# A change to a kernel

A Trainium2 kernel in Tile. Each change is traced through the code before it is run; then its result is given, and at the end why.

## The inputs

From the reference program:

~~~python
D_MODEL = 1024
BATCH = 1
SEQ = 512
DEPTH = 1
POOL_WIDTH = D_MODEL // 2
POOL_WINDOWS = (2, 4, 8, 16)
N_POOL_GROUPS = len(POOL_WINDOWS)
POOL_GROUP = POOL_WIDTH // N_POOL_GROUPS
N_HEADS = 8
HEAD_DIM = 64
ATTN_WIDTH = N_HEADS * HEAD_DIM
MOBA_BLOCK = 256
MOBA_TOPK = 3
Q_CHUNK = 32
D_FF = 4 * D_MODEL
N_BRANCHES = 2
IN_WIDTH = POOL_WIDTH + 3 * ATTN_WIDTH + N_BRANCHES * D_MODEL
EPS = 1e-6
NEG = -1e30
DEPTH_2 = 2
N_MIXERS = 2
N_DIFF_LAYERS = (DEPTH_2 + 1) // 2
N_SWA_LAYERS = DEPTH_2 // 2
DIFF_HEADS = 8
DIFF_HEAD_DIM = D_MODEL // DIFF_HEADS // 2
DIFF_Q_BLOCK = 128
SWA_Q_HEADS = 16
SWA_KV_HEADS = 4
SWA_GROUP = SWA_Q_HEADS // SWA_KV_HEADS
SWA_HEAD_DIM = D_MODEL // SWA_Q_HEADS
WINDOW = 128
SWA_BLOCK = WINDOW
ROPE_DIM = 64
ROPE_THETA = 10000.0
D_FF_2 = 2816
CONV_WIDTH = 3
PLE_DIM = 256
_drawn_inputs = setup_inputs
def setup_inputs(seed=0):
    out = dict(first_inputs(seed))
    for name, value in second_inputs(seed + 1).items():
        if name != "x":
            out[name + "_2"] = value
    return out
def setup_inputs(seed=0):
    import zlib
    import numpy as np
    out = dict(_drawn_inputs(seed))
    spreads = {}
    factors = {'norm_mix_pre': 3.202,
     'b_gate': 25.634,
     'pool_scale': 11.615,
     'norm_mix_post': 11.205,
     'norm_mlp_pre': 17.527,
     'norm_mlp_post': 13.638,
     'ple_norm_2': 52.101,
     'diff_lambda_2': 5.525,
     'diff_subln_2': 9.155,
     'swa_sinks_2': 29.904,
     'ffn_conv_b_2': 14.106,
     'attn_norm_2': 2.691,
     'ffn_norm_2': 5.331}
    for name, (base, spread) in spreads.items():
        noise = np.random.default_rng([zlib.crc32(name.encode()), seed]).standard_normal(out[name].shape)
        drawn = base * np.exp(spread * noise) if base else spread * noise
        out[name] = __import__('jax').numpy.asarray(drawn.astype(out[name].dtype))
    for name, factor in factors.items():
        out[name] = (out[name] * factor).astype(out[name].dtype)
    return out
~~~

## The kernel

This version passes the check below. Parts that the changes do not touch are left out, as marked.

~~~python
import numpy as np
from contextlib import ExitStack
import concourse.bass as bass
import concourse.tile as tile
from concourse import mybir
F32 = mybir.dt.float32
F32R = mybir.dt.float32r
I32 = mybir.dt.int32
AF = mybir.ActivationFunctionType
OP = mybir.AluOpType
AX = mybir.AxisListType
PSUM = bass.MemoryType.PSUM
S = 512
D = 1024
KT = D // 128
NT = S // 128
# ... lines 17 to 21 left out
FT2 = FF2 // 128
# ... lines 23 to 26 left out
class Net:
    def __init__(self, tc, a, out, ctx, stop=None):
        self.tc, self.nc, self.a, self.out, self.ctx, self.stop = tc, tc.nc, a, out, ctx, stop
        pool = lambda *p, **k: ctx.enter_context(tc.tile_pool(*p, **k))
        self.const = pool(name="const", bufs=1)
        self.wp = pool(name="wp", bufs=3)
        self.up = pool(name="up", bufs=1)
        self.hp = pool(name="hp", bufs=1)
        self.ps = pool(name="ps", bufs=1, space=PSUM)
# ... lines 36 to 40 left out
    def mm_ps(self, shape=(128, S)):
        banks = (("mm", 2), ("sc", 2), ("mm", 2), ("sc", 2), ("pv", 1))[:self.wide]
        self.bank = (self.bank + 1) % len(banks)
        tag, bufs = banks[self.bank]
        return self.ps.tile(list(shape), F32, name=tag, tag=tag, bufs=bufs)
    def sc_ps(self, shape=(128, S)):
        return self.ps.tile(list(shape), F32, name="sc", tag="sc", bufs=2)
    def pv_ps(self, shape=(128, S)):
        return self.ps.tile(list(shape), F32, name="pv", tag="pv", bufs=1)
    def st_ps(self, shape=(128, S)):
        return self.ps.tile(list(shape), F32, name="st", tag="st", bufs=1)
    def tr_ps(self, shape=(128, S)):
        return self.ps.tile(list(shape), F32, name="tr", tag="tr", bufs=2)
    def split(self, src, hi, lo, scale=None):
        nc = self.nc
        if scale is None:
            nc.scalar.activation(hi, src, AF.Copy)
            nc.vector.tensor_tensor(lo, src, f32(hi), op=OP.subtract)
        else:
            nc.scalar.activation(hi, src, AF.Copy, scale=scale)
            nc.vector.scalar_tensor_tensor(lo, src, scale, f32(hi), op0=OP.mult, op1=OP.subtract)
    def w_split(self, src, shape, tag="w"):
        nc = self.nc
        hi = self.wp.tile(shape, F32R, name="whi", tag="whi", bufs=4)
        lo = self.wp.tile(shape, F32R, name="wlo", tag="wlo", bufs=4)
        self.turn += 1
        if self.turn % 3 == 0:
            nc.gpsimd.tensor_scalar(hi, src, 1.0, 1.0, op0=OP.mult, op1=OP.mult)
        else:
            nc.scalar.activation(hi, src, AF.Copy)
        nc.vector.tensor_tensor(lo, src, f32(hi), op=OP.subtract)
        return hi, lo
    def stage(self, w, k0, kt, c0, nc_):
        st = self.wp.tile([128, kt, nc_], F32, name="wst", tag="wst", bufs=2)
        self.nc.sync.dma_start(st, w[k0 * 128:(k0 + kt) * 128, c0:c0 + nc_].rearrange("(k p) n -> p k n", p=128))
        return st
    def mm3(self, ps, a, b, first, last):
        nc = self.nc
        (ah, al), (bh, bl) = a, b
        nc.tensor.matmul(ps, ah, bh, start=first, stop=False)
        nc.tensor.matmul(ps, ah, bl, start=False, stop=False)
        nc.tensor.matmul(ps, al, bh, start=False, stop=last)
    def tiles(self, w, k0, kt, cols):
        for i in range(0, len(cols), 2):
            pair = cols[i:i + 2]
            if len(pair) == 2 and pair[1] != pair[0] + 128:
                st = self.wp.tile([128, kt, 256], F32, name="wst", tag="wst", bufs=2)
                for j, c in enumerate(pair):
                    self.nc.sync.dma_start(st[:, :, j * 128:(j + 1) * 128],
                                           w[k0 * 128:(k0 + kt) * 128, c:c + 128].rearrange("(k p) n -> p k n", p=128))
            else:
# ... lines 92 to 105 stand in the diff
            for i, k in enumerate(order):
                if ready and n == 0:
                    yield ready(k)
                for j in range(m):
                    wh, wl = ahead[j]
                    self.mm3(ps[j], (wh[:, k, :], wl[:, k, :]), x[k], i == 0, i == kt - 1)
                    yield 648.0
            ahead = ahead[m:]
# ... lines 114 to 121 stand in the diff
        at, us = zip(*pace)
        state = {"held": None, "end": False}
        def advance():
            if state["held"] is not None:
                if state["held"] not in self.marks:
                    return None
                state["held"] = None
            while True:
                try:
                    r = next(lin)
                except StopIteration:
# ... lines 133 to 150 left out
        for r in att:
# ... lines 152 to 157 left out
                    assert d is not None or r in self.marks, r
                    l += d or 0.0
                continue
            part = min(part + 0.35, 0.9)
            run(float(np.interp(stage + part, at, us)) * 1e3)
        run(1e12)
        assert state["end"]
    def consts(self):
        nc, a, const = self.nc, self.a, self.const
        self.ident = const.tile([128, 128], F32, name="ident")
        ji = const.tile([128, 128], F32, name="ji")
# ... lines 169 to 176 stand in the diff
        for name in ("norm_mix_pre", "norm_mix_post", "norm_mlp_pre", "norm_mlp_post", "attn_norm_2", "ffn_norm_2",
                     "ple_norm_2", "final_norm_2", "b_gate", "pool_scale", "diff_subln_2"):
            src = a[name]
            src = src.rearrange("(r c) -> r c", c=128) if len(src.shape) == 1 else \
                src.rearrange("l (r c) -> (l r) c", c=128)
            self.col[name] = (n, src)
            n += src.shape[0]
# ... lines 184 to 199 stand in the diff
    def late_consts(self):
        nc, a = self.nc, self.a
        with self.tc.tile_pool(name="rt", bufs=1) as rt:
            pos = rt.tile([128, S], I32, name="pos")
            nc.scalar.dma_start(pos, a["positions_2"].to_broadcast([128, S]))
            inv = rt.tile([128, 2], F32, name="inv")
            nc.scalar.dma_start(inv, a["rope_const"])
            ang = rt.tile([128, S], F32, name="ang")
            nc.vector.tensor_copy(ang, pos)
            nc.vector.tensor_scalar(ang, ang, inv[:, 0:1], None, op0=OP.mult)
            self.cos = self.dr.tile([128, S], F32, name="cos")
# ... lines 211 to 213 left out
            c2 = 2 * np.pi - 6.28125
            kk = rt.tile([128, S], F32, name="kk")
            for dst, shift, add in ((self.sin, 0.0, 0.0), (self.cos, 0.25, np.pi / 2)):
                nc.vector.tensor_scalar(kk, ang, 1.0 / (2 * np.pi), shift, op0=OP.mult, op1=OP.add)
                nc.vector.tensor_scalar(kk, kk, magic, None, op0=OP.add)
                nc.vector.tensor_scalar(kk, kk, -magic, None, op0=OP.add)
                r = rt.tile([128, S], F32, name="red", tag="red")
                nc.vector.scalar_tensor_tensor(r, kk, -c1, ang, op0=OP.mult, op1=OP.add)
                nc.vector.scalar_tensor_tensor(r, kk, -c2, r, op0=OP.mult, op1=OP.add)
                nc.vector.tensor_scalar(r, r, float(add), float(np.float32(3.1415925)), op0=OP.add, op1=OP.min)
# ... lines 224 to 229 stand in the diff
        for _ in range(3):
            nc.vector.scalar_tensor_tensor(tmp, y, -0.5, y, op0=OP.mult, op1=OP.mult)
            nc.vector.tensor_tensor(tmp, tmp, x, op=OP.mult)
            nc.vector.scalar_tensor_tensor(y, tmp, 1.5, y, op0=OP.add, op1=OP.mult)
    def col_stats(self, acc, which):
        ps = self.st_ps((128, NT))
        for t in range(NT):
            self.nc.tensor.matmul(ps[:, t:t + 1], acc[:, t * 128:(t + 1) * 128], self.ones[:, which:which + 1],
                                  start=True, stop=True)
        return ps
    def bcast(self, col):
        ps = self.st_ps()
        for t in range(NT):
            self.nc.tensor.transpose(ps[:, t * 128:(t + 1) * 128], col[:, t:t + 1].to_broadcast([128, 128]), self.ident)
# ... lines 244 to 246 left out
    def sq_add(self, src, fast=False):
        nc = self.nc
        if self.acc is None:
            self.acc = self.up.tile([128, S], F32, name="acc", tag="acc", bufs=1)
            nc.scalar.activation(self.acc, src, AF.Square)
        else:
            sq = self.up.tile([128, S], F32, name="sq", tag="sq", bufs=1)
            nc.scalar.activation(sq, src, AF.Square)
            eng = nc.vector if fast else nc.gpsimd
            eng.tensor_tensor(self.acc, self.acc, sq, op=OP.add)
    def rstd(self, wide=True):
        nc = self.nc
        ps = self.col_stats(self.acc, 0)
# ... lines 260 to 262 left out
        nc.vector.tensor_scalar(x, ps, EPS, None, op0=OP.add)
# ... lines 264 to 266 left out
        R = self.up.tile([128, S], F32, name="R", tag="R", bufs=1)
        nc.scalar.activation(R, self.bcast(y), AF.Copy)
        return y, R
    def u_tiles(self):
        self.u = [(self.up.tile([128, S], F32R, name="uh%d" % k, tag="uh%d" % k),
                   self.up.tile([128, S], F32R, name="ul%d" % k, tag="ul%d" % k)) for k in range(KT)]
    def pre(self, n, src, gain, gi, fast=False):
        if n == 0:
            self.sq_start()
            self.u_tiles()
        self.split(src, *self.u[n], scale=self.c(gain, gi * KT + n))
        self.sq_add(src, fast or n == KT - 1)
    def load_x(self):
        nc = self.nc
        x = self.a["x"].rearrange("b (t p) d -> p (b t) d", p=128)
# ... lines 282 to 292 stand in the diff
                    nc.tensor.transpose(ps[:, t * 128:(t + 1) * 128], xt[:, t, n * 128:(n + 1) * 128], self.ident)
                if n % 2:
# ... lines 295 to 307 stand in the diff
            nc.vector.reciprocal(rc, cnt)
            pwst = pb.tile([128, 4, 128], F32, name="pwst")
            nc.sync.dma_start(pwst, self.a["pool_w"].rearrange("l g c d -> c (l g) d"))
            pwh = pb.tile([128, 4, 128], F32R, name="pwh")
            pwl = pb.tile([128, 4, 128], F32R, name="pwl")
            self.split(pwst, pwh, pwl)
            def evac_p(g, ps):
                w = 2 << g
                p = pb.tile([128, 16 + S], F32, name="p", tag="p", bufs=2)
                nc.gpsimd.memset(p[:, :16], 0.0)
                nc.vector.tensor_tensor(p[:, 16:], ps, R, op=OP.mult)
                s = p
                for lvl in range(g + 1):
                    sh = 1 << lvl
                    s2 = pb.tile([128, 16 + S], F32, name="ws", tag="ws", bufs=2)
# ... lines 323 to 325 left out
                y = pb.tile([128, S], F32, name="py", tag="py", bufs=2)
                nc.vector.scalar_tensor_tensor(y[:, w:], s[:, 16 + w:], 1.0 / w, p[:, 16 + w:], op0=OP.mult,
                                               op1=OP.subtract)
                nc.vector.tensor_tensor(y[:, :w], s[:, 16:16 + w], rc[:, :w], op=OP.mult)
                nc.vector.tensor_tensor(y[:, :w], y[:, :w], p[:, 16:16 + w], op=OP.subtract)
                yh = pb.tile([128, S], F32R, name="pyh", tag="pyh", bufs=2)
                yl = pb.tile([128, S], F32R, name="pyl", tag="pyl", bufs=2)
                self.split(y, yh, yl)
                yp = self.pv_ps()
                self.mm3(yp, (pwh[:, g, :], pwl[:, g, :]), (yh, yl), True, True)
                sh_ = pb.tile([128, S], F32R, name="psh%d" % g)
# ... lines 337 to 344 stand in the diff
                nc.scalar.activation(m[n], t, AF.Sigmoid, bias=self.c("b_gate", n))
            self.linear(win, self.u, [2048 + n * 128 for n in range(KT)], evac_g)
            def evac_y(n, ps):
                nc.vector.tensor_tensor(m[n], m[n], ps, op=OP.mult)
            self.linear(self.a["w_branch_pool"][0], ysp, [n * 128 for n in range(KT)], evac_y)
    def v_steps(self, w, c0, Rcol, dst, x):
        st = self.stage(w, 0, KT, c0, 256)
        wt = [self.w_split(st[:, 4 * i:4 * i + 4, :], [128, 4, 256]) for i in range(2)]
        for t in range(NT):
            ps = self.mm_ps((128, 256))
            for k in range(KT):
                wh, wl = wt[k // 4]
                uh, ul = x[k]
                tt = slice(t * 128, (t + 1) * 128)
                self.mm3(ps, (uh[:, tt], ul[:, tt]), (wh[:, k % 4, :], wl[:, k % 4, :]), k == 0, k == KT - 1)
                yield 330.0
            self.split(ps, *dst(t), scale=Rcol[:, t:t + 1])
    def moba(self, win, R, Rcol, P):
# ... lines 363 to 369 left out
        for j in range(2):
            nc.vector.tensor_copy(sel[:, j, :], self.ident[0:2, j:j + 1].to_broadcast([2, 256]))
        V = P.tile([128, NT, 2, 512], F32R, name="V")
        QK = {}
        def lin():
            for half in range(2):
                cc = slice(half * 256, (half + 1) * 256)
                yield from self.v_steps(win, 1536 + half * 256, Rcol, lambda t: (V[:, t, 0, cc], V[:, t, 1, cc]), self.u)
                if half == 0:
# ... lines 379 to 383 left out
            yield from self.linear_steps(win, self.u, [3072 + n * 128 for n in range(3)], self.evac_ga)
        def qk(i):
            def evac(n, ps):
                f = P.tile([128, S], F32, name="qkf%d" % n, tag="qkf%d" % n, bufs=1)
                nc.vector.tensor_tensor(f, ps, R, op=OP.mult)
                hi = P.tile([128, S], F32R, name="qkh%d" % n, tag="qkh%d" % n, bufs=2)
                lo = P.tile([128, S], F32R, name="qkl%d" % n, tag="qkl%d" % n, bufs=2)
                self.split(f, hi, lo, 0.125 if n == 0 else None)
                QK[i, n] = (f, hi, lo)
                if n:
                    km = P.tile([128, 2], F32, name="km", tag="km", bufs=2)
                    nc.gpsimd.memset(km, 0.0)
                    for j in range(2):
                        pp = slice(64 * j, 64 * j + 64)
                        nc.vector.reduce_sum(km[pp, j:j + 1], f[pp, :256], axis=AX.X)
                    QK[i, 2] = km
                    self.marks.add(("qk", i))
            return self.linear_steps(win, self.u, [512 + i * 128, 1024 + i * 128], evac)
# ... lines 402 to 409 left out
        MK, PR, TH = {}, {}, {}
        def scores(h, t):
            i, j = divmod(h, 2)
            pp = slice(64 * j, 64 * j + 64)
            (_, qh, ql), (_, kh, kl) = QK[i, 0], QK[i, 1]
            if t == 0:
# ... lines 416 to 418 left out
                nc.vector.tensor_scalar(si, self.ident, 2.0 ** -(h + 1), None, op0=OP.mult)
                MK["si"] = si
            n = (t + 1) * 128
            qs = slice(t * 128, n)
# ... lines 423 to 429 left out
            st = P.tile([128, 4], F32, name="st", tag="st", bufs=4)
            nc.vector.reduce_max(st[:, 1:2], s, axis=AX.X, negate=True)
            p = P.tile([128, S], F32, name="pr", tag="pr", bufs=3)
            self.exp = nc.scalar.activation(p[:, :n], s, AF.Exp, bias=st[:, 1:2], accum_out=st[:, 2:3])
            nc.vector.reciprocal(st[:, 3:4], st[:, 2:3])
            nc.gpsimd.tensor_scalar(p[:, :n], p[:, :n], st[:, 3:4], 1.0, op0=OP.mult, op1=OP.mult)
            PR[h, t] = p
        def flip(h, t):
# ... lines 438 to 440 left out
            tp = self.tr_ps()
            for b in range(t + 1):
                nc.tensor.transpose(tp[:, b * 128:(b + 1) * 128], p[:, b * 128:(b + 1) * 128], self.ident)
            src = tp[:, :n].rearrange("p (b q) -> p b q", q=128)
            self.split(src, Th[:, t:t + 3 * t + 1:3, :], Tl[:, t:t + 3 * t + 1:3, :])
        def values(h):
            i, j = divmod(h, 2)
            pp = slice(64 * j, 64 * j + 64)
            Th, Tl = TH[h]
            ov = self.pv_ps((64, S))
            hs = slice(h * 64, h * 64 + 64)
# ... lines 452 to 456 left out
            self.split(ov, ah[pp, :], al[pp, :])
# ... lines 458 to 479 left out
    def block1(self):
        nc, tc, a = self.nc, self.tc, self.a
        self.hd = [self.dr.tile([128, S], F32, name="hd%d" % n) for n in range(KT)]
        self.load_x()
        win = a["w_in"][0]
        Rcol, R = self.rstd()
        self.mp = self.h
        self.pool_branch(win, R)
        if self.stop == "pool":
            return self.mp
        with tc.tile_pool(name="b1a", bufs=1) as ba:
# ... lines 491 to 497 left out
            with tc.tile_pool(name="moba", bufs=1) as P:
                self.moba(win, R, Rcol, P)
            if self.stop == "moba":
                return [f32(self.ao[i][0]) for i in range(4)] + [f32(self.ao[i][1]) for i in range(4)]
            with tc.tile_pool(name="b1m", bufs=1) as bm:
                mh = [(bm.tile([128, S], F32R, name="mh%d" % n), bm.tile([128, S], F32R, name="ml%d" % n))
                      for n in range(KT)]
                hr = [bm.tile([128, S], F32, name="hr%d" % n) for n in range(KT)]
                def evac_ya(n, ps):
                    t = self.ga[n]
                    with tc.issue_after(self.exp.ins):
                        nc.scalar.activation(t, t, AF.Sigmoid, bias=self.c("b_gate", KT + n))
                    nc.vector.tensor_tensor(t, t, ps, op=OP.mult)
                    nc.gpsimd.tensor_tensor(t, t, self.mp[n], op=OP.add)
                    self.split(t, *mh[n])
                for n in range(KT):
                    if n >= 3:
                        self.linear(win, self.u, [3072 + n * 128], lambda j, ps: self.evac_ga(n, ps))
                    self.linear(a["w_branch_attn"][0], self.ao, [n * 128], lambda j, ps: evac_ya(n, ps))
                for n in range(KT):
# ... lines 518 to 520 left out
                def evac_o(n, ps):
                    nc.scalar.activation(yt[n], ps, AF.Copy, scale=self.c("norm_mix_post", n))
                    self.sq_add(ps, n == KT - 1)
                self.linear(a["w_out"][0], mh, [n * 128 for n in range(KT)], evac_o)
# ... lines 525 to 527 left out
        with tc.tile_pool(name="mlp", bufs=1) as M:
            self.late_consts()
            _, R = self.rstd()
            y = [M.tile([128, S], F32, name="y%d" % n) for n in range(KT)]
            for g in range(FF1 // 1024):
                at = []
                def evac_up(n, ps):
                    t = M.tile([128, S], F32, name="t", tag="t", bufs=2)
                    nc.vector.scalar_tensor_tensor(t, ps, 0.0, R, op0=OP.max, op1=OP.mult)
                    s = M.tile([128, S], F32, name="s", tag="s", bufs=2)
                    nc.scalar.activation(s, t, AF.Square)
                    hi = M.tile([128, S], F32R, name="ah", tag="ah", bufs=12)
# ... lines 540 to 546 stand in the diff
                    if g == 0:
                        nc.scalar.activation(y[n], ps, AF.Copy)
                    else:
                        nc.vector.tensor_tensor(y[n], ps, y[n], op=OP.add)
# ... lines 551 to 557 stand in the diff
        _, R = self.rstd()
        for n in range(KT):
            nc.vector.tensor_tensor(y[n], y[n], R, op=OP.mult)
            nc.gpsimd.tensor_tensor(self.h[n], h[n], y[n], op=OP.add)
            self.pre(n, self.h[n], gain, gi, fast=True)
    def rope(self, P, ps, cosR, sinR, hi, lo, scale=None):
        nc = self.nc
        x = P.tile([128, S], F32, name="rx", tag="rx", bufs=2)
        nc.scalar.activation(x, ps, AF.Copy)
        sw = P.tile([128, S], F32, name="rs", tag="rs", bufs=2)
        for b in range(4):
# ... lines 569 to 573 left out
        self.split(x, hi, lo, scale)
# ... lines 575 to 584 left out
    def diff(self):
# ... lines 586 to 588 left out
        with tc.tile_pool(name="diff", bufs=1) as P:
# ... lines 590 to 603 left out
            o = [(P.tile([128, S], F32R, name="oh%d" % i), P.tile([128, S], F32R, name="ol%d" % i)) for i in range(KT)]
            QK, V, PR, TH, SUM, OV, Y = {}, {}, {}, {}, {}, {}, {}
            def lin():
                for h in range(KT):
# ... lines 608 to 617 left out
                yield from self.linear_steps(a["diff_w_o_2"][0], o, [n * 128 for n in range(KT)], evac_o, group=3,
                                             ready=lambda k: ("o", k))
            def qk(h):
                def evac(n, ps):
                    hi = P.tile([128, S], F32R, name="dh%d" % n, tag="dh%d" % n, bufs=2)
                    lo = P.tile([128, S], F32R, name="dl%d" % n, tag="dl%d" % n, bufs=2)
                    self.rope(P, ps, cosR, sinR, hi, lo, 0.125 if n == 0 else None)
                    QK[h, n] = (hi, lo)
                    if n:
                        self.marks.add(("dqk", h))
                return self.linear_steps(w, self.u, [h * 128, 1024 + h * 128], evac)
# ... lines 629 to 632 left out
            def scores(h, t):
# ... lines 634 to 637 left out
                qs = slice(t * 128, t * 128 + 128)
                st = P.tile([128, 8], F32, name="st", tag="st", bufs=4)
                pr = []
                for m in range(2):
                    pp = slice(64 * m, 64 * m + 64)
                    ps = self.sc_ps()
                    self.mm3(ps, (qh[pp, qs], ql[pp, qs]), (kh[pp, :], kl[pp, :]), True, True)
                    nc.vector.reduce_max(st[:, m:m + 1], ps, axis=AX.X, negate=True)
                    p = P.tile([128, S], F32, name="pr%d" % m, tag="pr%d" % m, bufs=2 - m)
                    acc = sums[:, t:t + 1] if m == 0 else st[:, 4:5]
                    nc.scalar.activation(p, ps, AF.Exp, bias=st[:, m:m + 1], accum_out=acc)
                    pr.append(p)
                nc.vector.reciprocal(st[:, 5:6], st[:, 4:5])
                nc.vector.scalar_tensor_tensor(st[:, 6:7], sums[:, t:t + 1], nlam, st[:, 5:6], op0=OP.mult,
                                               op1=OP.mult)
                nc.vector.scalar_tensor_tensor(pr[0], pr[1], st[:, 6:7], pr[0], op0=OP.mult, op1=OP.add)
                PR[h, t] = pr[0]
            def flip(h, t):
                half = t // 2
                if t % 2 == 0:
                    TH[h, half] = (P.tile([128, NT, 256], F32R, name="Th", tag="Th", bufs=2),
                                   P.tile([128, NT, 256], F32R, name="Tl", tag="Tl", bufs=2))
                Th, Tl = TH[h, half]
                p = PR[h, t]
                tp = self.tr_ps()
                for b in range(NT):
                    nc.tensor.transpose(tp[:, b * 128:(b + 1) * 128], p[:, b * 128:(b + 1) * 128], self.ident)
                cs = slice((t % 2) * 128, (t % 2) * 128 + 128)
                self.split(tp.rearrange("p (b q) -> p b q", q=128), Th[:, :, cs], Tl[:, :, cs])
            def values(h, half):
                vs = slice((h % 2) * 128, (h % 2) * 128 + 128)
                if half == 0:
                    OV[h] = self.pv_ps()
                Th, Tl = TH[h, half]
                vt = V[h // 2]
                for b in range(NT):
                    self.mm3(OV[h][:, half * 256:half * 256 + 256], (vt[:, b, 0, vs], vt[:, b, 1, vs]),
                             (Th[:, b, :], Tl[:, b, :]), b == 0, b == NT - 1)
                if half:
                    of = P.tile([128, S], F32, name="of", tag="of", bufs=1)
                    nc.scalar.activation(of, OV[h], AF.Copy)
# ... lines 679 to 690 left out
            def norm(h):
# ... lines 692 to 694 left out
                self.split(of, *o[h])
            def att():
                for g in range(37):
# ... lines 698 to 711 left out
                    if g >= 3 and (g - 3) % 2 == 0 and (g - 3) // 2 < 16:
                        h, half = divmod((g - 3) // 2, 2)
                        yield ("dv", h // 2)
                        values(h, half)
                        if h % 2 and half:
# ... lines 717 to 726 left out
            def evac_o(n, ps):
                nc.vector.tensor_tensor(self.h[n], ps, self.h[n], op=OP.add)
                self.pre(n, self.h[n], "ffn_norm_2", 0)
# ... lines 730 to 732 left out
    def swa(self):
# ... lines 734 to 737 left out
        with tc.tile_pool(name="swa", bufs=1) as P:
# ... lines 739 to 741 left out
            nc.vector.tensor_copy(identr, self.ident)
# ... lines 743 to 754 left out
            o = [(P.tile([128, S], F32R, name="oh%d" % i), P.tile([128, S], F32R, name="ol%d" % i)) for i in range(KT)]
            V = P.tile([128, NT, 2, 256], F32R, name="V")
            K, Q, PR, TH, ST = [], {}, {}, {}, {}
            heads = [(g, s, i) for g in range(2) for i in range(4) for s in range(2)]
            def evac_k(n, ps):
                hi = P.tile([128, S], F32R, name="kh%d" % n)
                lo = P.tile([128, S], F32R, name="kl%d" % n)
                self.rope(P, ps, cosR, sinR, hi, lo)
                K.append((hi, lo))
            def q_steps(g, j):
                st = self.wp.tile([128, KT, 2, 2, 64], F32, name="wst", tag="wst", bufs=2)
                for s in range(2):
                    c0 = (g * 8 + s * 4 + 2 * j) * 64
                    nc.sync.dma_start(st[:, :, s].rearrange("p k a b -> p k (a b)"),
                                      w[:, c0:c0 + 128].rearrange("(k p) n -> p k n", p=128))
                wt = []
                for i in range(2):
                    hi = self.wp.tile([128, KT, 2, 64], F32R, name="whi", tag="whi", bufs=4)
                    lo = self.wp.tile([128, KT, 2, 64], F32R, name="wlo", tag="wlo", bufs=4)
                    nc.scalar.activation(hi, st[:, :, :, i, :], AF.Copy)
                    nc.vector.tensor_tensor(lo, st[:, :, :, i, :], f32(hi), op=OP.subtract)
                    wt.append((hi, lo))
                for i in range(2):
                    hi, lo = wt[i]
# ... lines 779 to 782 left out
                    for k in range(KT):
                        self.mm3(ps, (hi[:, k].rearrange("p a b -> p (a b)"), lo[:, k].rearrange("p a b -> p (a b)")),
                                 self.u[k], k == 0, k == KT - 1)
# ... lines 786 to 791 left out
            def lin():
                yield from self.linear_steps(w, self.u, [1024, 1152], evac_k)
# ... lines 794 to 799 left out
                yield from self.linear_steps(a["swa_w_o_2"][0], o, [n * 128 for n in range(KT)], evac_o, group=3,
                                             order=[0, 1, 2, 3, 4, 6, 5, 7], ready=lambda k: ("so", k))
            def span(t):
                return max(t - 1, 0), min(t + 2, NT)
            def scores(n, t):
                g, s, i = heads[n]
                h = g * 8 + s * 4 + i
                pp = slice(64 * s, 64 * s + 64)
                (qh, ql), (kh, kl) = Q[g, i], K[g]
                if t == 0:
                    ST[n] = P.tile([128, 5, NT], F32, name="st", tag="st", bufs=3)
                st = ST[n]
                b0, b1 = span(t)
                w_ = (b1 - b0) * 128
                qs = slice(t * 128, t * 128 + 128)
                ks = slice(b0 * 128, b1 * 128)
# ... lines 816 to 818 left out
                self.mm3(sc, (qh[pp, qs], ql[pp, qs]), (kh[pp, ks], kl[pp, ks]), True, False)
                nc.tensor.matmul(sc, identr, band[:, c0:c0 + w_], start=False, stop=True)
                nc.vector.reduce_max(st[:, 0, t:t + 1], sc, axis=AX.X, negate=True)
                nc.vector.tensor_scalar(st[:, 1, t:t + 1], st[:, 0, t:t + 1], nsink[:, h:h + 1], None, op0=OP.min)
                p = P.tile([128, 384], F32, name="pr", tag="pr", bufs=5)
                nc.scalar.activation(p[:, :w_], sc, AF.Exp, bias=st[:, 1, t:t + 1], accum_out=st[:, 2, t:t + 1])
                PR[n, t] = p
                if t % 2:
                    ts = slice(t - 1, t + 1)
                    nc.scalar.activation(st[:, 3, ts], st[:, 1, ts], AF.Exp, bias=sink[:, h:h + 1])
                    nc.vector.tensor_tensor(st[:, 4, ts], st[:, 2, ts], st[:, 3, ts], op=OP.add)
                    nc.vector.reciprocal(st[:, 4, ts], st[:, 4, ts])
                    for t_ in (t - 1, t):
                        b0, b1 = span(t_)
                        p = PR[n, t_]
                        nc.gpsimd.tensor_scalar(p[:, :(b1 - b0) * 128], p[:, :(b1 - b0) * 128], st[:, 4, t_:t_ + 1], 1.0,
                                                op0=OP.mult, op1=OP.mult)
            def flip(n, t):
# ... lines 837 to 842 left out
                tp = self.tr_ps()
                for b in range(b1 - b0):
                    nc.tensor.transpose(tp[:, b * 128:(b + 1) * 128], p[:, b * 128:(b + 1) * 128], self.ident)
                d0 = 2 * b0 + t
                d1 = d0 + 2 * (b1 - b0 - 1) + 1
                self.split(tp[:, :(b1 - b0) * 128].rearrange("p (b q) -> p b q", q=128), Th[:, d0:d1:2, :],
                           Tl[:, d0:d1:2, :])
            def values(n):
# ... lines 851 to 855 left out
                vs = slice(kv * 64, kv * 64 + 64)
# ... lines 857 to 863 left out
                po = slice((h % 2) * 64, (h % 2) * 64 + 64)
                self.split(ov, oh[po, :], ol[po, :])
            def att():
                done = []
                for g in range(69):
# ... lines 869 to 882 left out
                    if g >= 8 and (g - 8) % 4 == 0:
# ... lines 884 to 886 left out
                        if n in (7, 11, 15):
                            done.append((g + 2, {7: (0, 1, 2, 3), 11: (4, 6), 15: (5, 7)}[n]))
                    for when, ks in done:
                        if when == g:
                            for k in ks:
                                self.marks.add(("so", k))
                for _, ks in done:
                    for k in ks:
                        self.marks.add(("so", k))
            def evac_o(n, ps):
                nc.vector.tensor_tensor(self.h[n], ps, self.h[n], op=OP.add)
                self.pre(n, self.h[n], "ffn_norm_2", 1)
            if True:
                self.weave(att(), lin(), [(0, 41), (44, 63), (63, 63), (68, 77)])
            self.wide = 5
    def ffn(self, l):
        nc, tc, a = self.nc, self.tc, self.a
# ... lines 904 to 917 stand in the diff
            for gi, gn in enumerate(groups):
                at = []
                gt = {}
                def conv(ps, ft):
                    u = P.tile([128, S + 2], F32, name="cu", tag="cu", bufs=3)
                    nc.gpsimd.memset(u[:, 0:S + 2:S + 1], 0.0)
                    nc.vector.tensor_tensor(u[:, 1:S + 1], ps, R, op=OP.mult)
                    v = P.tile([128, S], F32, name="cv", tag="cv", bufs=4)
                    nc.scalar.activation(v, u[:, 1:S + 1], AF.Identity, bias=cc[:, 3, ft:ft + 1],
                                         scale=cc[:, 1, ft:ft + 1])
                    nc.vector.scalar_tensor_tensor(v, u[:, 0:S], cc[:, 0, ft:ft + 1], v, op0=OP.mult, op1=OP.add)
                    nc.vector.scalar_tensor_tensor(v, u[:, 2:S + 2], cc[:, 2, ft:ft + 1], v, op0=OP.mult, op1=OP.add)
                    return v
                def evac(j, ps, f):
                    if j == 0:
                        v = conv(ps, f)
                        nc.scalar.activation(v, v, AF.Silu)
                        gt[f] = v
                    else:
                        v = conv(ps, FT2 + f)
                        nc.gpsimd.tensor_tensor(v, v, gt[f], op=OP.mult)
                        hi = P.tile([128, S], F32R, name="ah", tag="ah", bufs=10)
                        lo = P.tile([128, S], F32R, name="al", tag="al", bufs=10)
                        self.split(v, hi, lo)
                        at.append((hi, lo))
# ... lines 943 to 949 stand in the diff
                    elif gi == 1:
                        nc.vector.tensor_tensor(y[n], ps, y[n], op=OP.add)
                        nc.gpsimd.tensor_tensor(self.h[n], self.h[n], y[n], op=OP.add)
# ... lines 953 to 959 stand in the diff
        with tc.tile_pool(name="ple", bufs=1) as P:
            pt = P.tile([128, NT, 256], F32, name="pt")
            nc.sync.dma_start(pt, a["p_2"][l, 0].rearrange("(t p) d -> p t d", p=128))
            pp = []
            for k in range(2):
                ps = self.tr_ps()
                for t in range(NT):
                    nc.tensor.transpose(ps[:, t * 128:(t + 1) * 128], pt[:, t, k * 128:(k + 1) * 128], self.ident)
                hi = P.tile([128, S], F32R, name="ph%d" % k)
                lo = P.tile([128, S], F32R, name="pl%d" % k)
                self.split(ps, hi, lo)
                pp.append((hi, lo))
            pj = []
            def evac_p(n, ps):
                t = P.tile([128, S], F32, name="pj%d" % n)
                nc.scalar.activation(t, ps, AF.Copy)
                pj.append(t)
            self.linear(a["ple_w_proj_2"][l], pp, [n * 128 for n in range(KT)], evac_p)
            _, R = self.rstd()
            self.sq_start()
            ot = P.tile([128, NT, D], F32, name="ot") if l else None
            def evac_g(n, ps):
                t = P.tile([128, S], F32, name="t", tag="t", bufs=2)
                nc.vector.tensor_tensor(t, ps, R, op=OP.mult)
                nc.scalar.activation(t, t, AF.Sigmoid)
                nc.vector.tensor_tensor(t, t, pj[n], op=OP.mult)
                h = self.h[n]
                nc.vector.tensor_tensor(h, h, t, op=OP.add)
                if l:
                    self.sq_add(h, n == KT - 1)
                    g = P.tile([128, S], F32, name="hg", tag="hg", bufs=2)
                    nc.scalar.activation(g, h, AF.Copy, scale=self.c("final_norm_2", n))
                    tp = self.tr_ps()
# ... lines 993 to 999 stand in the diff
                return
            y, _ = self.rstd(wide=False)
            for t in range(NT):
                if t % 2:
                    nc.scalar.activation(ot[:, t], ot[:, t], AF.Copy, scale=y[:, t:t + 1])
                else:
                    nc.vector.tensor_scalar(ot[:, t], ot[:, t], y[:, t:t + 1], None, op0=OP.mult)
                (nc.sync if t % 2 == 0 else nc.scalar).dma_start(self.out[0, t * 128:(t + 1) * 128, :], ot[:, t])
    def run(self):
        r = self.block1()
# ... lines 1010 to 1028 left out
_INS = ["x", "norm_mix_pre", "w_in", "b_gate", "pool_w", "pool_scale", "w_branch_pool", "w_branch_attn", "w_out",
        "norm_mix_post", "norm_mlp_pre", "w_up", "w_down", "norm_mlp_post", "p_2", "positions_2", "attn_norm_2",
        "ffn_norm_2", "ple_norm_2", "final_norm_2", "diff_w_qkv_2", "diff_w_o_2", "diff_lambda_2", "diff_subln_2",
        "swa_w_qkv_2", "swa_w_o_2", "swa_sinks_2", "ffn_w_up_2", "ffn_conv_w_2", "ffn_conv_b_2", "ffn_w_down_2",
        "ple_w_proj_2", "ple_w_gate_2"]
# ... lines 1034 to 1040 left out
def kernel(**inputs):
# ... lines 1042 to 1046 left out
    a = {n: nc.dram_tensor(n, v.shape, mybir.dt.from_np(v.dtype), kind="ExternalInput").ap()
# ... lines 1048 to 1053 left out
~~~

## The check

Each version is built for the chip and then run in the instruction-level simulator with its race detector on. The run must end, and the outputs must be finite and agree with the reference within bounds. A version can fail by a data race, a semaphore race, a deadlock, NaN or inf, wrong values, a read of memory that it has not written, or a refusal by the build. The simulator fills memory that was never written with NaN and refuses most reads of bytes that still belong to an earlier tile. Tile gives a tile its slot at its first write; tiles of one tag take their slots in the order in which the code first writes them, while other ready work may be reordered; a deadlock over slots is found when the kernel is built.

## Change 1, to the kernel above

~~~diff
--- before.py
+++ after.py
@@ -92,14 +92,14 @@
                 st = self.stage(w, k0, kt, pair[0], 128 * len(pair))
             for j in range(len(pair)):
                 yield self.w_split(st[:, :, j * 128:(j + 1) * 128], [128, kt, 128])
-    def linear_steps(self, w, x, cols, evac, k0=0, group=1, order=None, ready=None):
+    def linear_steps(self, w, x, cols, evac, k0=0, group=1, order=None, ready=None, first=None, ahead=()):
         kt = len(x)
         order = order or list(range(kt))
-        src = self.tiles(w, k0, kt, cols)
-        ahead = []
+        ahead = list(ahead)
+        src = self.tiles(w, k0, kt, cols[len(ahead):])
         n = 0
         while n < len(cols):
-            m = min(group, len(cols) - n)
+            m = min(first if first and n == 0 else group, len(cols) - n)
             while len(ahead) < min(m + 2, 4) and len(ahead) + n < len(cols):
                 ahead.append(next(src))
             ps = [self.mm_ps() for _ in range(m)]
@@ -114,8 +114,8 @@
             for j in range(m):
                 evac(n + j, ps[j])
             n += m
-    def linear(self, w, x, cols, evac, k0=0):
-        for _ in self.linear_steps(w, x, cols, evac, k0):
+    def linear(self, w, x, cols, evac, k0=0, first=None, ahead=()):
+        for _ in self.linear_steps(w, x, cols, evac, k0, first=first, ahead=ahead):
             pass
     def weave(self, att, lin, pace):
         l = 0.0
@@ -169,8 +169,6 @@
         nc.gpsimd.iota(ji, pattern=[[1, 128]], base=0, channel_multiplier=-1,
                        allow_small_or_imprecise_dtypes=True)
         nc.vector.tensor_scalar(self.ident, ji, 0.0, None, op0=OP.is_equal)
-        self.rows = const.tile([128, 128], F32, name="rows")
-        nc.gpsimd.memset(self.rows, 0.0)
         self.cols = const.tile([128, 128], F32, name="cols")
         self.col = {}
         n = 0
@@ -184,16 +182,20 @@
         self.ones = const.tile([128, 2], F32, name="ones")
         nc.vector.memset(self.ones[:, 0:1], 1.0 / D)
         nc.vector.memset(self.ones[:, 1:2], 1.0 / 128)
-    def load_cols(self, names):
-        nc = self.nc
-        n0, n1 = 128, 0
+        warm = const.tile([128, 2], F32, name="warm")
+        nc.scalar.activation(warm, self.ones, AF.Copy)
+        self.cc = [const.tile([128, 4, 2 * FT2], F32, name="cc%d" % l) for l in range(2)]
+    def load_cols(self, names, pool):
+        nc = self.nc
+        n0 = self.col[names[0]][0]
+        n1 = self.col[names[-1]][0] + self.col[names[-1]][1].shape[0]
+        rows = pool.tile([n1 - n0, 128], F32, name="rows")
         for name in names:
             n, src = self.col[name]
-            nc.scalar.dma_start(self.rows[n:n + src.shape[0], :], src)
-            n0, n1 = min(n0, n), max(n1, n + src.shape[0])
-        ps = self.tr_ps((128, 128))
-        nc.tensor.transpose(ps, self.rows, self.ident)
-        nc.vector.tensor_copy(self.cols[:, n0:n1], ps[:, n0:n1])
+            nc.scalar.dma_start(rows[n - n0:n - n0 + src.shape[0], :], src)
+        ps = self.tr_ps((128, n1 - n0))
+        nc.tensor.transpose(ps, rows, self.ident[:n1 - n0, :n1 - n0])
+        nc.vector.tensor_copy(self.cols[:, n0:n1], ps)
     def c(self, name, i):
         j = self.col[name][0] + i
         return self.cols[:, j:j + 1]
@@ -224,6 +226,14 @@
                 nc.vector.tensor_scalar(r, r, float(np.float32(-3.1415925)), None, op0=OP.max)
                 nc.scalar.activation(r, r, AF.Sin, scale=inv[:, 1:2] if dst is self.sin else 1.0)
                 nc.scalar.dma_start(dst, r)
+            for l in range(2):
+                for i in range(4):
+                    rows = rt.tile([2 * FT2, 128], F32, name="crow", tag="crow", bufs=2)
+                    src = a["ffn_conv_w_2"][l, i] if i < 3 else a["ffn_conv_b_2"][l]
+                    nc.scalar.dma_start(rows, src.rearrange("(r c) -> r c", c=128))
+                    ps = self.tr_ps((128, 2 * FT2))
+                    nc.tensor.transpose(ps, rows, self.ident[:2 * FT2, :2 * FT2])
+                    nc.vector.tensor_copy(self.cc[l][:, i, :], ps)
     def rsqrt(self, x, y, tmp):
         nc = self.nc
         nc.vector.tensor_scalar(y.bitcast(I32), x.bitcast(I32), -0.5, RSQRT_SEED, op0=OP.mult, op1=OP.add)
@@ -282,11 +292,12 @@
         self.h = [self.hp.tile([128, S], F32, name="h%d" % n, tag="h%d" % n) for n in range(KT)]
         with self.tc.tile_pool(name="xp", bufs=1) as xp:
             xt = xp.tile([128, NT, D], F32, name="xt")
+            self.first = []
             for c in range(4):
                 nc.sync.dma_start(xt[:, :, c * 256:(c + 1) * 256], x[:, :, c * 256:(c + 1) * 256])
                 if c == 0:
-                    self.load_cols(["norm_mix_pre"])
-            self.load_cols(list(self.col)[1:])
+                    self.load_cols(["norm_mix_pre"], xp)
+                    self.first = self.first_tiles(self.a["w_in"][0])
             for n in range(KT):
                 ps = self.tr_ps()
                 for t in range(NT):
@@ -295,13 +306,30 @@
                     nc.scalar.activation(self.h[n], ps, AF.Copy)
                 else:
                     nc.vector.tensor_copy(self.h[n], ps)
+                self.pre(n, self.h[n], "norm_mix_pre", 0)
+            for n in range(KT):
                 nc.scalar.dma_start(self.hd[n], self.h[n])
-                self.pre(n, self.h[n], "norm_mix_pre", 0)
+    def first_tiles(self, w):
+        st = self.wp.tile([128, KT, 256], F32, name="wst", tag="wst", bufs=2)
+        for half in range(2):
+            self.nc.sync.dma_start(st[:, 4 * half:4 * half + 4, :],
+                                   w[512 * half:512 * half + 512, 0:256].rearrange("(k p) n -> p k n", p=128))
+        out = []
+        for j in range(2):
+            out.append((self.wp.tile([128, KT, 128], F32R, name="whi", tag="whi", bufs=4),
+                        self.wp.tile([128, KT, 128], F32R, name="wlo", tag="wlo", bufs=4)))
+        for half in range(2):
+            ks = slice(4 * half, 4 * half + 4)
+            for j in range(2):
+                hi, lo = out[j]
+                self.split(st[:, ks, j * 128:(j + 1) * 128], hi[:, ks, :], lo[:, ks, :])
+        return out
     def pool_branch(self, win, R):
         nc = self.nc
         m = self.mp
         ysp = []
         with self.tc.tile_pool(name="pb", bufs=1) as pb:
+            self.load_cols(list(self.col)[1:], pb)
             cnt = pb.tile([128, 16], F32, name="cnt")
             rc = pb.tile([128, 16], F32, name="rc")
             nc.gpsimd.iota(cnt, pattern=[[1, 16]], base=1, channel_multiplier=0, allow_small_or_imprecise_dtypes=True)
@@ -337,8 +365,7 @@
                 sl_ = pb.tile([128, S], F32R, name="psl%d" % g)
                 self.split(yp, sh_, sl_, scale=self.c("pool_scale", g))
                 ysp.append((sh_, sl_))
-            self.linear(win, self.u, [g * 128 for g in range(4)], evac_p)
-            gates = {}
+            self.linear(win, self.u, [g * 128 for g in range(4)], evac_p, first=2, ahead=self.first)
             def evac_g(n, ps):
                 t = pb.tile([128, S], F32, name="gt", tag="gt", bufs=2)
                 nc.vector.tensor_tensor(t, ps, R, op=OP.mult)
@@ -540,7 +567,8 @@
                     lo = M.tile([128, S], F32R, name="al", tag="al", bufs=12)
                     self.split(s, hi, lo)
                     at.append((hi, lo))
-                self.linear(a["w_up"][0], self.u, [g * 1024 + n * 128 for n in range(8)], evac_up)
+                self.linear(a["w_up"][0], self.u, [g * 1024 + n * 128 for n in range(8)], evac_up,
+                            first=3 if g == 0 else None)
                 if g == 3:
                     self.sq_start()
                 def evac_dn(n, ps):
@@ -551,7 +579,7 @@
                     if g == 3:
                         self.sq_add(y[n], n == KT - 1)
                         nc.scalar.activation(y[n], y[n], AF.Copy, scale=self.c("norm_mlp_post", n))
-                self.linear(a["w_down"][0], at, [n * 128 for n in range(KT)], evac_dn, k0=g * 8)
+                self.linear(a["w_down"][0], at, [n * 128 for n in range(KT)], evac_dn, k0=g * 8, first=3)
             self.post(y, self.h, "attn_norm_2", 0)
     def post(self, y, h, gain, gi):
         nc = self.nc
@@ -904,14 +932,7 @@
         _, R = self.rstd()
         wu, wd = a["ffn_w_up_2"][l], a["ffn_w_down_2"][l]
         with tc.tile_pool(name="ffn", bufs=1) as P:
-            cc = P.tile([128, 4, 2 * FT2], F32, name="cc")
-            for i in range(4):
-                rows = P.tile([2 * FT2, 128], F32, name="crow", tag="crow", bufs=2)
-                src = a["ffn_conv_w_2"][l, i] if i < 3 else a["ffn_conv_b_2"][l]
-                nc.scalar.dma_start(rows, src.rearrange("(r c) -> r c", c=128))
-                ps = self.tr_ps((128, 2 * FT2))
-                nc.tensor.transpose(ps, rows, self.ident[:2 * FT2, :2 * FT2])
-                nc.vector.tensor_copy(cc[:, i, :], ps)
+            cc = self.cc[l]
             y = [P.tile([128, S], F32, name="y%d" % n) for n in range(KT)]
             groups = [8, 8, 6]
             f0 = 0
@@ -943,7 +964,7 @@
                 cols = []
                 for f in range(f0, f0 + gn):
                     cols += [f * 128, FF2 + f * 128]
-                self.linear(wu, self.u, cols, lambda n, ps: evac(n % 2, ps, f0 + n // 2))
+                self.linear(wu, self.u, cols, lambda n, ps: evac(n % 2, ps, f0 + n // 2), first=3 if gi == 0 else None)
                 def evac_dn(n, ps):
                     if gi == 0:
                         nc.scalar.activation(y[n], ps, AF.Copy)
@@ -953,7 +974,7 @@
                     else:
                         nc.vector.tensor_tensor(self.h[n], ps, self.h[n], op=OP.add)
                         self.pre(n, self.h[n], "ple_norm_2", l)
-                self.linear(wd, at, [n * 128 for n in range(KT)], evac_dn, k0=f0)
+                self.linear(wd, at, [n * 128 for n in range(KT)], evac_dn, k0=f0, first=3)
                 f0 += gn
     def ple(self, l):
         nc, tc, a = self.nc, self.tc, self.a
@@ -993,7 +1014,7 @@
                     for t_ in range(NT):
                         nc.tensor.transpose(tp[:, t_ * 128:(t_ + 1) * 128], g[:, t_ * 128:(t_ + 1) * 128], self.ident)
                     nc.vector.tensor_copy(ot[:, :, n * 128:(n + 1) * 128], tp.rearrange("p (t q) -> p t q", q=128))
-            self.linear(a["ple_w_gate_2"][l], self.u, [n * 128 for n in range(KT)], evac_g)
+            self.linear(a["ple_w_gate_2"][l], self.u, [n * 128 for n in range(KT)], evac_g, first=3)
             if l == 0:
                 for n in range(KT):
                     self.pre(n, self.h[n], "attn_norm_2", 1)
~~~

### Trace

1. The diff in order:
- `linear_steps`/`linear`: new `first` (size of the first group) and `ahead` (tiles already split). Touches tags wst, whi, wlo and the `mm_ps` banks.
- `consts`: drops `self.rows` and its memset. Adds `warm` [128,2] and `cc0`, `cc1` [128,4,44].
- `load_cols(names, pool)`: an exact-height `rows` tile, transposed through tag tr.
- `late_consts`: takes over the conv-constant loads (crow, tr, `self.cc`).
- `load_x`: calls `first_tiles`; the `hd` stores come after all `pre` calls.
- `pool_branch`: loads the other columns, passes `first=2, ahead=self.first`, drops `gates`.
- MLP, ffn and ple linears: `first=3`. ffn: `cc = self.cc[l]`.

2. Group arithmetic. Is any column skipped or split twice? In `pool_branch`, `ahead` holds two pairs, so `cols[len(ahead):]` is [256, 384]. At n=0, m=min(2,4)=2; the loop needs min(4,4)=4 tiles, so two come from `src`. The matmuls use `ahead[0]` and `ahead[1]`, then `ahead = ahead[m:]` leaves two. At n=2, m=1 the fill stops because 2+2<4 is false; n=3 takes the last. For `first=3` with 8 columns: four are pulled, three used, one is left; at n=3 the need is 3, so two more are pulled; the last trip n=7 uses the eighth. Column and `evac(n + j, ...)` indices agree. Calls without the new arguments give `list(())` and the old path.

3. Weight slots. whi and wlo have 4 bufs. At the first group four tiles are live, exactly 4. The fifth is asked for only at n=3, after the first group's matmuls have been traced, so its slot's release depends on earlier work only. In the pool linear, `first_tiles` takes two and `src` two: four. wst has 2 bufs, read only by the splits. The first-write order in `first_tiles` is hi0, lo0, hi1, lo1, matching per-tag order. No cycle.

4. `first_tiles` contents. `w[512 * half:512 * half + 512, 0:256]` gives four k tiles into `st[:, 4*half:4*half+4, :]`. Both halves of both hi and lo are written, ks 0:4 and 4:8, for columns 0:128 and 128:256. `mm3` reads `wh[:, k, :]` for k 0..7. Split uses ACT and VectorE on SBUF, both legal. Every byte read has a writer, and the columns match 0 and 128.

5. PSUM for groups of three. Can three accumulators exceed the banks? `banks` sliced by `self.wide` gives mm, sc, mm, sc, pv. With width 2, 3 or 4, any three consecutive picks hold at most two of mm or two of sc; with 5 they can also hold one pv. Every tag then has enough bufs. Only width 1 would make three mm tiles wait on an evacuation that follows them. The line `self.wide = 5` ends `swa`, which covers the ffn after it; the settings after moba and diff, and the initial one, are in left-out lines. No printed line gives width 1 at the affected calls. Each accumulator has its own 2 KiB bank, so interleaved `start` flags do not clear each other; the Trainium skill's PSUM page says the clear covers one bank per quadrant.

6. The pool group of two, with `yp = self.pv_ps()` inside `evac_p`. If `ps[1]` were the single pv bank, `yp` of g=0 would wait for the read of `ps[1]` in `evac_p(1)`. That read needs only `ps[1]`, R and a second p slot (bufs 2), not yp, so it can be issued as other ready work. Moreover, load_x calls no `mm_ps`, so the picks are the first two of the rotation; starting at 0 or -1, neither is pv. The start value is left out. No cycle is established.

7. `load_cols`. Do all rows have a writer now that the memset is gone? Names occur in `self.col` order with consecutive n. For norm_mix_pre n0=0, n1=8, rows [8,128]. For the rest, sizes 8, 8, 8, 16, 16, 16, 8, 16, 4, 1 sum to 101: n0=8, n1=109. Each name's DMA fills `n - n0` onwards, leaving no gap. The transpose takes [101,128] with identity [101,101] to [128,101], within one bank, fp32 throughout, so the 2-byte pairing of transposes does not arise. VectorE copies PSUM to `self.cols[:, n0:n1]`. Matched in shape and written in full.

8. First readers of the columns. `pre` in `load_x` reads only norm_mix_pre, loaded at c==0. pool_scale and b_gate are read in `pool_branch`, after the second load at its top; later names come later still. The writer precedes every reader in program order, and Tile adds the semaphores.

9. The delayed `hd` stores. `self.mp = self.h`, and the gate activation overwrites `m[n]`. The store from `h[n]` is traced before that, so Tile records the write-after-read wait. `pre` only reads h. The stored value is still x.

10. `self.cc`. Written in `late_consts` for l=0,1 and i=0..3, covering [128,4,44]; `late_consts` runs in block1's MLP, before either ffn. crow rotates over 2 bufs with 44 rows fully loaded; tr is used and evacuated each trip. The ident slice and PSUM read are legal. `conv` reads `cc[:, 0..3, ft]`, ft up to 43. The const pool outlives both ffn calls. `warm` reads `ones` after both memsets have written its two columns.

11. Evacuations with first=3. ffn n=0,1,2 are gate f0, up f0, gate f0+1; `gt[f]` is set before its up use, and cv has 4 bufs. In the gi==2 down pass `pre(0)` allocates u tiles whose old readers, the wu matmuls, are earlier. `sq_add` still runs in n order. In ple, `evac_g` uses tr, which the groups do not. Nothing loops back.

12. Space. Const changes by 2*704+8-512, under 1 KiB; rt grows by 1 KiB, xp and pb by 512 B each, and the ffn pool shrinks. The totals for moba, diff and swa cannot be formed because of left-out lines; growth there is only the sub-1 KiB const change.

13. Weighing. No certain fault was found. The riskiest new access is the three-accumulator group, closed by the alternating `banks` tuple for any width above 1; the removed memset is closed by contiguous row loads. A slot deadlock from an unseen width, or space, is the residual. The forecast is a pass.

Verdict before the run: it passes the check (chance of passing: 85 in 100).

### Result

The version passed the check.

## Why change 1 passed

A near version read memory that it had not written, or went out of bounds:

~~~text
RuntimeError: Attempt to read data for sbuf tensor cols_76 (id: 8) accessed memory that's uninitialized
~~~

From that version to this one:

~~~diff
--- before.py
+++ after.py
@@ -330,4 +330,5 @@
         ysp = []
         with self.tc.tile_pool(name="pb", bufs=1) as pb:
+            self.load_cols(list(self.col)[1:], pb)
             cnt = pb.tile([128, 16], F32, name="cnt")
             rc = pb.tile([128, 16], F32, name="rc")
@@ -366,5 +367,4 @@
                 ysp.append((sh_, sl_))
             self.linear(win, self.u, [g * 128 for g in range(4)], evac_p, first=2, ahead=self.first)
-            self.load_cols(list(self.col)[1:], pb)
             def evac_g(n, ps):
                 t = pb.tile([128, S], F32, name="gt", tag="gt", bufs=2)
~~~

The place most easily broken is the split of the column load. `load_x` now loads only `norm_mix_pre`; the columns of every other name in `self.col` are written by the second `load_cols`. The first reader of those is inside the pool linear: `evac_p` ends in `self.split(yp, sh_, sl_, scale=self.c("pool_scale", g))`. This version calls `self.load_cols(list(self.col)[1:], pb)` at the top of `pool_branch`, before that linear, so the write of `self.cols[:, n0:n1]` stands before the reads in program order.

The near version ran the same call only after `self.linear(win, self.u, [g * 128 for g in range(4)], evac_p, first=2, ahead=self.first)`. Its message says a read of `cols_76` "accessed memory that's uninitialized". The message names the tensor, not the reader; the `pool_scale` scale in `evac_p` is the likely one, since between the two call positions it is the only printed read of a later column. The rule, that memory never written may as a rule not be read, comes from the check and the message.

The load itself leaves no gap without the removed memset: the rows are contiguous and `rows` is `[n1 - n0, 128]`, fully filled.

On a chip. No chip run of this version is shown, and a pass in the simulator leaves that open.

The trace in hindsight. The forecast was right. Step 8 decided it: it named `pool_scale` as read in `pool_branch` and placed the second load at the top, before it; the near version's message confirms that this order matters. Step 7 supports it, and its total of 101 rows, n0=8 and n1=109 recounts. Step 5 rested on a left-out setting of `self.wide`, step 6 on the left-out start value of `self.bank`, and step 12 on space totals that could not be formed; the pass settles these for the build and the simulator only. Step 13 ranked the three-accumulator group as the riskiest access, while the near version failed at the column load that step 8 had closed.

To carry over. When a constant load is split and part of it moved later, list every reader of each column, including those inside evacuation callbacks such as `evac_p`, and check that the load stands before the call that runs the callback.
